# A change to a kernel

A Trainium2 kernel in raw Bass. Each change is traced through the code before it is run; then its result is given, and at the end why.

## The inputs

From the reference program:

~~~python
D_MODEL = 1024
BATCH = 1
SEQ = 2048
DEPTH = 1
DEC_BATCH = 8
DEC_SEQ = 1
PAST_LEN = 16384
PAGE_SIZE = 128
D_MIX = D_MODEL
W_A = D_MIX // 2
H_A = 4
DH_A = W_A // H_A
W_B = D_MIX - W_A
G_B = 4
DG_B = W_B // G_B
CHUNK_B = 128
MLSTM_CHUNK = 128
CONV_W = 4
QK_W = 2 * W_A
D_IN = QK_W + 2 * W_A + 2 * H_A + 2 * W_B
SPLIT_POINTS = (QK_W, QK_W + W_A, QK_W + 2 * W_A, QK_W + 2 * W_A + H_A, QK_W + 2 * W_A + 2 * H_A, QK_W + 2 * W_A + 2 * H_A + W_B)
N_GROUPS = 4
EXPERTS_PER_GROUP = 8
N_EXPERTS = N_GROUPS * EXPERTS_PER_GROUP
TOP_K_IN_GROUP = 2
D_FF_EXPERT = D_MODEL // 2
MOE_BLOCK = 128
PLE_DIM = 256
EPS = 1e-6
kernel_name = 'hymba_mlstm_chunkmlp_hmoe_step'
_drawn_inputs = setup_inputs
def setup_inputs(seed: int = 0) -> dict:
    key = jax.random.key(seed)
    ks = iter(jax.random.split(key, 48))
    def nrm(shape, scale):
        return scale * jax.random.normal(next(ks), shape, jnp.float32)
    def gain(shape):
        return 1.0 + nrm(shape, 0.05)
    f_bias = jnp.linspace(3.0, 6.0, H_A, dtype=jnp.float32)[None, :] + nrm((DEPTH, H_A), 0.1)
    return {
        'x_prompt': nrm((BATCH, SEQ, D_MODEL), 1.0),
        'x_sample': nrm((DEC_BATCH, DEC_SEQ, D_MODEL), 1.0),
        'state_C': nrm((DEPTH, DEC_BATCH, H_A, DH_A, DH_A), 0.3),
        'state_n': nrm((DEPTH, DEC_BATCH, H_A, DH_A), 0.3),
        'state_m': jax.random.uniform(next(ks), (DEPTH, DEC_BATCH, H_A), jnp.float32, -1.0, 2.0),
        'state_conv': nrm((DEPTH, DEC_BATCH, CONV_W - 1, QK_W), 1.0),
        'p_prompt': nrm((DEPTH, BATCH, SEQ, PLE_DIM), 1.0),
        'p_sample': nrm((DEPTH, DEC_BATCH, DEC_SEQ, PLE_DIM), 1.0),
        'norm_mix_g': gain((DEPTH, D_MODEL)),
        'w_in': nrm((DEPTH, D_MODEL, D_IN), D_MODEL ** -0.5),
        'conv_w': nrm((DEPTH, CONV_W, QK_W), CONV_W ** -0.5),
        'conv_b': nrm((DEPTH, QK_W), 0.02),
        'b_igate': nrm((DEPTH, H_A), 0.1),
        'b_fgate': f_bias,
        'hnorm_g': gain((DEPTH, W_A)),
        'vnorm_g': gain((DEPTH, W_B)),
        'w_s': nrm((DEPTH, G_B, CHUNK_B, CHUNK_B), CHUNK_B ** -0.5),
        'b_s': 1.0 + nrm((DEPTH, G_B, CHUNK_B), 0.1),
        'w_out': nrm((DEPTH, D_MIX, D_MODEL), D_MIX ** -0.5),
        'norm_ffn_g': gain((DEPTH, D_MODEL)),
        'router_g_w': nrm((DEPTH, D_MODEL, N_GROUPS), D_MODEL ** -0.5),
        'router_g_b': nrm((DEPTH, N_GROUPS), 0.01),
        'router_e_w': nrm((DEPTH, D_MODEL, N_EXPERTS), D_MODEL ** -0.5),
        'router_e_b': nrm((DEPTH, N_EXPERTS), 0.01),
        'w1': nrm((DEPTH, N_EXPERTS, D_MODEL, D_FF_EXPERT), D_MODEL ** -0.5),
        'w3': nrm((DEPTH, N_EXPERTS, D_MODEL, D_FF_EXPERT), D_MODEL ** -0.5),
        'w2': nrm((DEPTH, N_EXPERTS, D_FF_EXPERT, D_MODEL), D_FF_EXPERT ** -0.5),
        'w_ple': nrm((DEPTH, PLE_DIM, D_MODEL), PLE_DIM ** -0.5),
        'ple_norm_g': gain((DEPTH, D_MODEL)),
        'w_ple_gate': nrm((DEPTH, D_MODEL, D_MODEL), D_MODEL ** -0.5),
        'final_norm_g': gain((D_MODEL,)),
    }
def setup_inputs(seed=0):
    import zlib
    import numpy as np
    out = dict(_drawn_inputs(seed))
    spreads = {}
    factors = {'router_g_b': 8.0, 'router_e_b': 4.867}
    for name, (base, spread) in spreads.items():
        noise = np.random.default_rng([zlib.crc32(name.encode()), seed]).standard_normal(out[name].shape)
        drawn = base * np.exp(spread * noise) if base else spread * noise
        out[name] = __import__('jax').numpy.asarray(drawn.astype(out[name].dtype))
    for name, factor in factors.items():
        out[name] = (out[name] * factor).astype(out[name].dtype)
    return out
~~~

## The kernel

This version passes the check below. Parts that the changes do not touch are left out, as marked.

~~~python
from contextlib import ExitStack
import concourse.bass as bass
from concourse import mybir
F32 = mybir.dt.float32
F32R = mybir.dt.float32r
I32 = mybir.dt.int32
ALU = mybir.AluOpType
ACT = mybir.ActivationFunctionType
AX = mybir.AxisListType.X
P = 128
D = 1024
KD = D // P
SEQ = 2048
NT = SEQ // P
NS = 8
NTILE = NT + 1
# ... lines 17 to 22 left out
NE = NG * EPG
FF = 512
KF = FF // P
CAP = SEQ + P
TAIL = 32
# ... lines 28 to 30 left out
TABLE = 36
SPARES = 12
# ... lines 33 to 35 left out
PARTS = 3
SLOTS = 4
PART = KD * FF
PIECE = 2 * 512
PIECES = PART // PIECE
RING = 5
# ... lines 42 to 45 left out
RH = PART // 2
# ... lines 47 to 52 left out
class Steps:
    def __init__(self, eng, sem, tile, per_tile):
        self.eng, self.sem, self.per = eng, sem, per_tile
        self.base = tile * per_tile
        self.n = 0
    def do(self, ins):
        ins.then_inc(self.sem, 1)
        self.n += 1
    def settle(self):
        self.eng.wait_ge(self.sem, self.base + self.n)
    def end(self):
        assert self.n == self.per, (self.sem, self.n)
def program(nc, a, o):
    with ExitStack() as whole:
        def sem(name):
            return whole.enter_context(nc.semaphore(name))
        def dram(name, shape, dt=F32):
            return nc.dram_tensor(name, shape, dt, kind="Internal").ap()
        def keep(name, shape, dt=F32):
            return whole.enter_context(nc.sbuf_tensor(name, shape, dt))
# ... lines 73 to 84 left out
        ident = keep("ident", [P, P])
        ones = keep("ones", [P, P])
        lead = keep("lead", [P, 2, NTILE])
        place = keep("place", [P, 2, NTILE])
# ... lines 89 to 95 stand in the diff
        entry = keep("entry", [P, 1], I32)
        w_hi = [keep(f"w_hi{s}", [P, PART], F32R) for s in range(2)]
        w_lo = [keep(f"w_lo{s}", [P, PART], F32R) for s in range(2)]
        shared = keep("shared", [P, RING * PIECE + P])
# ... lines 100 to 103 left out
        raw_loaded = [[sem(f"raw_loaded{m}_{c}") for c in range(2)] for m in range(PARTS)]
        rows_loaded = sem("rows_loaded")
        entry_loaded = sem("entry_loaded")
        hi_ready = sem("hi_ready")
        spare_filled = sem("spare_filled")
        def hold(pool, semaphore, value):
            pool.wait_ge(semaphore, value)
            pool.sem_inc(turn, 1)
        with ExitStack() as body:
            w_hi.append(body.enter_context(nc.sbuf_tensor("w_hi2", [P, PART], F32R)))
            w_lo.append(body.enter_context(nc.sbuf_tensor("w_lo2", [P, PART], F32R)))
            with ExitStack() as mix_scope:
                def sb(name, shape, dt=F32):
                    return mix_scope.enter_context(nc.sbuf_tensor(name, shape, dt))
# ... lines 118 to 125 left out
                rank32 = sb("rank32", [P, NE])
# ... lines 127 to 138 left out
                def own_sem(name):
                    owned.append(nc.alloc_semaphore(name=name))
# ... lines 141 to 163 left out
                def pairs(bank):
# ... lines 165 to 215 left out
                with ExitStack() as one_scope:
                    def s1(name, shape, dt=F32):
                        return one_scope.enter_context(nc.sbuf_tensor(name, shape, dt))
# ... lines 219 to 347 left out
                            def step(t):
                                if at(t, NT - 2):
                                    load_x(t + 3)
                                if at(t, NT - 1):
                                    keep_x(t + 2)
                                if not isinstance(t, int) or t > 0:
                                    keep_ha(t - 1)
                                if not isinstance(t, int):
                                    sp_.dma_start(y_dram[bass.ds(t * SPARE + NE * P + 2 * TAIL - 2 * SPARE, SPARE), :], x_rows[0:SPARE, :]
                                                  ).then_inc(spare_filled, 16)
# ... lines 358 to 554 left out
                            def copy(out, in_):
                                return act.activation(out, in_, ACT.Copy)
# ... lines 557 to 563 left out
                            def x_halves(n, r=P):
                                act.wait_ge(x_tp, n + 1)
                                if not isinstance(n, int) or n > 0:
                                    act.wait_ge(x_kept, 32 * n)
                                for half in range(2):
                                    copy(x_hi[:, 4 * half:4 * half + 4, 0:r], heads(T[half])[:, :, 0:r]).then_inc(x_hi_ready, 1)
# ... lines 570 to 924 left out
                            def step(t):
                                if not isinstance(t, int) or t > 0:
                                    rstd_heads(t - 1)
                                hold(pool, dm_exp, t + 1)
                                pool.tensor_tensor(dm[:, :, :], dm[:, :, :], tri_c[:, :].unsqueeze(1).to_broadcast([P, H, P]), ALU.mult).then_inc(dm_ready, 1)
                                if at(t, NT - 2):
                                    rstd_x(t + 3)
# ... lines 932 to 949 left out
                with ExitStack() as two_scope:
                    def s2(name, shape, dt=F32):
                        return two_scope.enter_context(nc.sbuf_tensor(name, shape, dt))
# ... lines 953 to 1046 left out
                    with nc.Block() as block:
                        @block.sync
                        def _(sp_):
# ... lines 1050 to 1138 left out
                            sp_.wait_ge(d_out, 32)
                            sp_.wait_ge(vn_ready, NTILE)
# ... lines 1141 to 1148 stand in the diff
                            sp_.wait_ge(hn_stored, 16 * NTILE)
                            sp_.wait_ge(v_out, 16)
# ... lines 1151 to 1244 left out
                        def _(act):
                            def copy(out, in_):
                                return act.activation(out, in_, ACT.Copy)
# ... lines 1248 to 1337 left out
                                act.activation(d_o8, d_o8, ACT.Tanh, scale=0.5).then_inc(d_act, 1)
# ... lines 1339 to 1344 stand in the diff
                            def norm_h(u, r):
# ... lines 1346 to 1349 left out
                                STT(hn[0:r, :], h_sb[0:r, :], stat[0:r, 9:10], gffn_b[0:r, :], ALU.mult, ALU.mult).then_inc(hn_ready, 1)
# ... lines 1351 to 1535 left out
                            tails, tailed, among, others, at, apart = (rt[:, k, :] for k in range(6))
# ... lines 1537 to 1539 left out
                            tl = lambda k: dve.wait_ge(rank_steps, k)
                            TS(blk[:, 0, 0:NE], POS, float(TAIL - 1 - P), None, ALU.add).then_inc(rank_steps, 1)
                            tl(1)
                            TS(blk[:, 1, 0:NE], blk[:, 0, 0:NE], 5, None, ALU.arith_shift_right).then_inc(rank_steps, 1)
                            tl(2)
                            TS(tails, blk[:, 1, 0:NE], 0.0, None, ALU.max).then_inc(rank_steps, 1)
# ... lines 1546 to 1613 stand in the diff
                            def gelu_squares(u, r, between=None):
# ... lines 1615 to 1638 left out
                            def do(ins):
                                ins.then_inc(d_steps, 1)
                                n[0] += 1
                            def settle():
                                hold(pool, d_steps, n[0])
                            TT = lambda out, a0, a1, op: pool.tensor_tensor(out, a0, a1, op)
                            TS = lambda out, a0, s0, s1_, op0, op1=None: (pool.tensor_scalar(out, a0, s0, s1_, op0, op1) if op1 else
# ... lines 1646 to 1703 left out
                            def step(u, r, r_next, r_last, sample=None):
                                if past(u, 0):
                                    rstd_h(u - 1, r_last)
                                if past(u, 1):
                                    scatter(u - 2, P)
                                def between():
                                    if past(u, 1):
                                        next_tokens(u - 2)
                                    if sample:
                                        sample()
                                if r_next:
                                    gelu_squares(u + 1, r_next, between)
                                else:
                                    between()
# ... lines 1718 to 1724 left out
                            scatter(NT - 1, P)
# ... lines 1726 to 1733 stand in the diff
                            hold(pool, entry_loaded, 16)
                            pool.indirect_dma_start(out=hn, out_offset=None, in_=hn_dram[0:NT * P + NS, :],
                                                    in_offset=bass.IndirectOffsetOnAxis(ap=entry[:, 0:1], axis=0)).then_inc(rows_loaded, 16)
            lo_ready = sem("lo_ready")
            w1_lo = sem("w1_lo")
            gate_lo = sem("gate_lo")
# ... lines 1740 to 1743 left out
            p_in = [shared[:, 3 * D + b * PLE:3 * D + (b + 1) * PLE] for b in range(2)]
            fing_b = shared[:, 4 * D:5 * D]
            p_rows = a["p_prompt"][0].rearrange("b s d -> (b s) d")
            with ExitStack() as expert_scope:
# ... lines 1748 to 1754 stand in the diff
                tanh_h = eb("tanh_h", [P, FF])
                up = eb("up", [P, FF])
                hid = eb("hid", [P, FF])
                hidT_hi = eb("hidT_hi", [P, KF, P], F32R)
# ... lines 1759 to 1764 stand in the diff
                hidT_t = eb("hidT_t", [P, P])
                y_t = eb("y_t", [P, D // TILES])
                entry_t = eb("entry_t", [TAIL, 1], I32)
                hot = shared[:, PART:PART + 2 * NTILE * NE].rearrange("p (w u e) -> p w u e", w=2, u=NTILE)
# ... lines 1769 to 1782 left out
                def expert_at(eng, s):
                    return entry_of(eng, 2, s, NE - 1)
                def span(eng, s):
                    return entry_of(eng, 0, s, MAXT - 1), entry_of(eng, 1, s, MAXT)
                def bounds(eng):
                    at_ = lambda k, low, top: eng.value_load(ends_of[0:1, k:k + 1], min_val=low, max_val=top)
                    return at_(0, 2, NE - 1), at_(1, 4, NE + 1), at_(2, NE - 1, NE + 2)
                def each_step(eng, ends, step):
                    pairs, tails, last = ends
# ... lines 1792 to 1800 left out
                def first_step(s):
                    return isinstance(s, int) and s == 0
# ... lines 1803 to 1808 left out
                raw_next = [sem(f"raw_next{c}") for c in range(2)]
# ... lines 1810 to 1817 left out
                def wait_lo(eng, s, m, c):
                    if m == 0 and c == 1:
                        eng.wait_ge(w1_lo, s + 1)
                    else:
                        eng.wait_ge(lo_ready, 5 * s + (1, 2 + c, 4 + c)[m])
# ... lines 1823 to 1869 stand in the diff
                            sp_.dma_start(p_in[b], p_rows[b * P:(b + 1) * P, :]).then_inc(pp_sem[b], 16)
                    @block.gpsimd
                    def _(pool):
                        def load_list(s):
                            x = expert_at(pool, s)
                            hold(pool, rows_loaded, 16 * s)
                            pool.dma_start(entry[:, :], list_dram[bass.ds(x * CAP, P), :]).then_inc(entry_loaded, 16)
# ... lines 1877 to 1882 left out
                        def gather_tail(i, at):
                            at = nc.s_assert_within(at, P, NE * CAP - TAIL, skip_runtime_bounds_check_because="a tail begins behind its expert's first rows")
# ... lines 1885 to 1898 left out
                        def step(s, tailed, last=False, apart=2):
                            if last:
                                return
                            if tailed:
                                mine, after = expert_at(pool, s + 1), expert_at(pool, s + apart)
                                first, end = span(pool, s + 1)
                            gather(s + 1)
                            if tailed:
                                with pool.Fori(first, end) as i:
                                    left = nc.s_assert_within(end - i - 1, 0, 127, skip_runtime_bounds_check_because="i runs from first to end - 1")
                                    more = (left + 127) >> 7
# ... lines 1910 to 1914 left out
                        ends = bounds(pool)
# ... lines 1916 to 1930 left out
                    def _(pe):
# ... lines 1932 to 1941 left out
                        def down(n, k):
                            wh, wl, cols = w_down(w_hi), w_down(w_lo), slice(n * 512, (n + 1) * 512)
                            begun = pe.matmul(Y[n][:, :], hidT_hi[:, k, :], wh[:, k, cols], start=(k == 0), stop=False)
                            pe.matmul(Y[n][:, :], hidT_hi[:, k, :], wl[:, k, cols], start=False, stop=False)
                            return begun, pe.matmul(Y[n][:, :], hidT_lo[:, k, :], wh[:, k, cols], start=False, stop=(k == KF - 1))
                        def ready_down(s):
                            if not first_step(s):
# ... lines 1949 to 1955 stand in the diff
                                    pe.wait_ge(*raw_in(s + 1, m, c))
                            pe.wait_ge(t_x_in, i + 1)
                            w13 = raw13[:, :].rearrange("p (m k n) -> p m k n", m=2, k=KD)
                            for k in range(KD):
                                for q in range(TILES):
# ... lines 1961 to 1969 stand in the diff
                            tail_transposes()
                            for c in range(2):
                                pe.wait_ge(*raw_in(s + 1, 2, c))
                            pe.wait_ge(t_y_in, i + 1)
                            pe.wait_ge(t_hidT_in, i + 1)
                            w2 = raw2[:, :].rearrange("p (k n) -> p k n", k=KF)
                            width = D // TILES
                            for k in range(KF):
                                for q in range(TILES):
                                    ins = pe.matmul(DOWN_T[q * TAIL:(q + 1) * TAIL, :], hidT_t[:, k * TAIL:(k + 1) * TAIL],
                                                    w2[:, k, q * width:(q + 1) * width], start=(k == 0), stop=(k == KF - 1))
                            ins.then_inc(t_down_mm, 1)
# ... lines 1982 to 1991 stand in the diff
                                ins.then_inc(done, 1)
                            if first_step(s):
                                pe.wait_ge(t_rows, 16)
                                tail_transposes()
                            for n in range(2):
                                if not last:
                                    transposes(s + 1, n)
                                if n == 0:
                                    if tailed:
                                        first, end = span(pe, s + 1)
# ... lines 2002 to 2007 left out
                            if tailed:
# ... lines 2009 to 2018 stand in the diff
                                begun, ended = down(1, k)
# ... lines 2020 to 2028 stand in the diff
                        def copy(out, in_):
                            return act.activation(out, in_, ACT.Copy)
                        def x_halves(e):
                            act.wait_ge(xe_tp, e + 1)
                            for n in range(2):
                                copy(x_hi[:, 4 * n:4 * n + 4, :], quarter(T[n])).then_inc(xe_hi_ready, 1)
# ... lines 2035 to 2042 stand in the diff
                        def tail(i, s):
# ... lines 2044 to 2046 left out
                            copy(hidT_t[:, :], HID_T).then_inc(t_hidT_in, 1)
# ... lines 2048 to 2055 left out
                        def y_halves(s):
                            act.wait_ge(y_stored, 16 * s)
                            for n, done in enumerate((tails_done, y1_mm)):
                                act.wait_ge(done, s)
                                copy(y_sb[:, n * 512:(n + 1) * 512], Y[n][:, :]).then_inc(y_in, 1)
                        def y_out(s):
                            mine = entry_of(act, 0, s - 1, MAXT)
                            row = nc.s_assert_within(mine * TAIL + s * P - P, 0, (NSTEP - 1) * P + MAXT * TAIL,
                                                     skip_runtime_bounds_check_because="first is at most MAXT and s at most NSTEP")
# ... lines 2065 to 2071 stand in the diff
                            if not first_step(s):
                                y_out(s)
                            if tailed:
                                first, end = span(act, s + 1)
# ... lines 2076 to 2078 left out
                            if first_step(s):
                                tail_x(0)
                            for n in range(2):
                                act.wait_ge(hid_tp, 2 * s + n + 1)
# ... lines 2083 to 2099 stand in the diff
                        act.wait_ge(t_stored, total * 16 + 16)
                        act.wait_ge(y_stored, ends[2] * 16 + 32)
                        act.sem_inc(turn, 1)
                    @block.vector
                    def _(dve):
                        STT = dve.scalar_tensor_tensor
                        def x_halves(e):
                            for n in range(2):
                                dve.wait_ge(xe_hi_ready, 2 * e + n + 1)
                                dve.tensor_tensor(x_lo[:, 4 * n:4 * n + 4, :], quarter(T[n]), x_hi[:, 4 * n:4 * n + 4, :].bitcast(F32),
                                                  ALU.subtract).then_inc(xe_lo_ready, 1)
                        def split(s, m, halves=(0, 1), signal=lo_ready):
                            for c in halves:
                                cols = slice(c * RH, (c + 1) * RH)
                                dve.wait_ge(hi_ready, 6 * s + 2 * m + c + 1)
                                dve.tensor_tensor(w_lo[m][:, cols], raw_of(s, m)[:, cols], w_hi[m][:, cols].bitcast(F32),
                                                  ALU.subtract).then_inc(signal, 1)
                        def tail(i):
                            dve.wait_ge(t_tanh, i + 1)
                            STT(up_t[:, :], tanh_t[:, :], 1.0, UP_T[:, 0:P], ALU.add, ALU.mult).then_inc(t_up, 1)
                            dve.wait_ge(t_up, i + 1)
                            STT(hid_t[:, :], up_t[:, :], 0.5, UP_T[:, P:2 * P], ALU.mult, ALU.mult).then_inc(t_hid, 1)
# ... lines 2122 to 2143 stand in the diff
                                choices_rows()
                            dve.wait_ge(tanh_done, s + 1)
                            STT(up[:, :], tanh_h[:, :], 1.0, H1[:, :], ALU.add, ALU.mult).then_inc(up_done, 1)
                            dve.wait_ge(up_done, s + 1)
                            dve.wait_ge(h3_mm, s + 1)
                            for n in range(2):
                                cols = slice(K_OF[n][0] * P, K_OF[n][1] * P)
                                STT(hid[:, cols], up[:, cols], 0.5, H3[:, cols], ALU.mult, ALU.mult).then_inc(hid_ready, 1)
                            for n in range(2):
                                dve.wait_ge(hidT_hi_ready, 2 * s + n + 1)
                                ks = slice(*K_OF[n])
                                dve.tensor_tensor(hidT_lo[:, ks, :], parts_of(AT[n], n), hidT_hi[:, ks, :].bitcast(F32),
# ... lines 2156 to 2171 stand in the diff
            h_in = [sb(f"h_in{b}", [P, D]) for b in range(2)]
            y1 = [sb(f"y1_{b}", [P, D]) for b in range(2)]
# ... lines 2174 to 2214 left out
            with nc.Block() as block:
                y_out = o["y_p"].rearrange("b s d -> (b s) d")
                @block.sync
                def _(sp_):
                    def load_h(t, b, r):
                        sp_.dma_start(h_in[b][0:r, :], h_dram[bass.ds(t * P, r), :]).then_inc(hp_sem[b], 16)
                    def load(t, b, r):
                        load_h(t, b, r)
                        src = p_rows[bass.ds(t * P, P), :] if r == P else a["p_sample"][0].rearrange("b s d -> (b s) d")
                        sp_.dma_start(p_in[b][0:r, :], src).then_inc(pp_sem[b], 16)
# ... lines 2225 to 2414 left out
~~~

## The check

Each version is built for the chip and then run in the instruction-level simulator with its race detector on. The run must end, and the outputs must be finite and agree with the reference within bounds. A version can fail by a data race, a semaphore race, a deadlock, NaN or inf, wrong values, a read of memory that it has not written, or a refusal by the build. The simulator fills memory that was never written with NaN and refuses most reads of bytes that still belong to an earlier tile. The race detector takes semaphore waits and drains, with what follows from them, as order. Queue order serves between TensorE's matmuls and transposes, except in the row-tile case below; on another engine it does not order a compute instruction's write after an earlier compute instruction's read, whatever the distance. It also counts as data races, when nothing orders them, two engines on one PSUM bank and 32-partition quadrant, reads included; two matmuls from different row tiles of one tiling mode into one bank and quadrant; and two Pool instructions in which different Q7 cores both read or both write the same 16 partitions, the cores being counted from each operand's start partition. A wait on an engine's compute instruction covers its earlier compute instructions. Most reads of SBUF or PSUM bytes last written under another tensor's name are refused, padding included.

## Change 1, to the kernel above

~~~diff
--- before.py
+++ after.py
@@ -89,7 +89,7 @@
         wtok = keep("wtok", [P, 2, NTILE])
         seen = keep("seen", [P, NE])
         blk = keep("blk", [P, 3, TABLE], I32)
-        ends_of = keep("ends_of", [P, 4], I32)
+        ends_of = keep("ends_of", [P, 5], I32)
         yrow = keep("yrow", [P, 2, NTILE], I32)
         neghalf = keep("neghalf", [P, 32])
         ecap = keep("ecap", [P, NE])
@@ -1141,8 +1141,9 @@
                             sp_.dma_start(o["v_s"][0].rearrange("b s (h c) -> (b s) h c", h=H), vn[0:NS, :, :]).then_inc(v_out, 16)
                             keep_hn(NT, NS)
                             sp_.wait_ge(log_mm, NTILE)
-                            sp_.wait_ge(rank_steps, 30)
-                            expert = sp_.value_load(blk[0:1, 2, 0:1], min_val=0, max_val=NE - 1)
+                            sp_.wait_ge(rank_steps, 8)
+                            expert = sp_.value_load(ends_of[0:1, 4:5], min_val=0, max_val=NE - 1)
+                            sp_.wait_ge(entry_loaded, 16)
                             for c in range(2):
                                 load_first(expert, c)
                             sp_.wait_ge(h_stored, 16 * NTILE)
@@ -1339,6 +1340,8 @@
                             tiles(step, {0: sample_gates, 1: sample_exps, 12: sample_squares})(act)
                             hn_halves(NT, NS)
                             routing_exps(NT, NS)
+                            act.wait_ge(raw_loaded[0][0], 16)
+                            copy(w_hi[0][:, 0:RH], shared[:, 0:RH]).then_inc(hi_ready, 1)
                         @block.vector
                         def _(dve):
                             TT, TS, STT = dve.tensor_tensor, dve.tensor_scalar, dve.scalar_tensor_tensor
@@ -1546,68 +1549,68 @@
                             tl(3)
                             TS(tailed, tails, 1.0, None, ALU.min).then_inc(rank_steps, 1)
                             tl(4)
+                            STT(apart, tailed, 64.0, number[:, 0:NE], ALU.mult, ALU.add).then_inc(rank_steps, 1)
+                            tl(5)
+                            dve.tensor_reduce(at_step[:, 7:8], apart, AX, ALU.min).then_inc(rank_steps, 1)
+                            tl(6)
+                            TS(ends_of[:, 4:5], at_step[:, 7:8], -1.0, None, ALU.add).then_inc(rank_steps, 1)
                             dve.tensor_tensor_scan(others, ones[:, 0:NE], tailed, 0.0, ALU.mult, ALU.add).then_inc(rank_steps, 1)
-                            tl(5)
+                            tl(8)
                             TT(among, others, tailed, ALU.subtract).then_inc(rank_steps, 1)
-                            TS(at_step[:, 0:1], others[:, NE - 1:NE], 2.0, -1.0, ALU.max, ALU.add).then_inc(rank_steps, 1)
+                            TS(at_step[:, 0:1], others[:, NE - 1:NE], 3.0, -2.0, ALU.max, ALU.add).then_inc(rank_steps, 1)
                             TS(at_step[:, 1:2], others[:, NE - 1:NE], -1.0, float(NE), ALU.mult, ALU.add).then_inc(rank_steps, 1)
-                            tl(8)
+                            tl(11)
                             TT(others, number[:, 0:NE], among, ALU.subtract).then_inc(rank_steps, 1)
                             TS(at_step[:, 1:2], at_step[:, 1:2], 4.0, -3.0, ALU.max, ALU.add).then_inc(rank_steps, 1)
-                            tl(10)
+                            STT(tails, tails, 64.0, number[:, 0:NE], ALU.mult, ALU.add).then_inc(rank_steps, 1)
+                            tl(14)
                             TT(at_step[:, 2:3], at_step[:, 1:2], at_step[:, 0:1], ALU.min).then_inc(rank_steps, 1)
-                            tl(11)
+                            tl(15)
                             TT(at_step[:, 3:4], at_step[:, 1:2], at_step[:, 2:3], ALU.subtract).then_inc(rank_steps, 1)
                             TS(at, among, at_step[:, 2:3], None, ALU.add).then_inc(rank_steps, 1)
                             TT(at_step[:, 6:7], at_step[:, 1:2], at_step[:, 0:1], ALU.add).then_inc(rank_steps, 1)
-                            tl(14)
+                            tl(18)
                             TS(apart, others, 2.0, at_step[:, 3:4], ALU.mult, ALU.subtract).then_inc(rank_steps, 1)
                             STT(at, among, 2.0, at, ALU.mult, ALU.min).then_inc(rank_steps, 1)
                             TS(at_step[:, 4:5], at_step[:, 3:4], 2.0, None, ALU.add).then_inc(rank_steps, 1)
-                            TS(at_step[:, 6:7], at_step[:, 6:7], 3.0, None, ALU.add).then_inc(rank_steps, 1)
-                            tl(18)
+                            TS(at_step[:, 6:7], at_step[:, 6:7], 4.0, None, ALU.add).then_inc(rank_steps, 1)
+                            tl(22)
                             STT(apart, apart, -3.0, others, ALU.add, ALU.max).then_inc(rank_steps, 1)
                             TS(at, at, at_step[:, 3:4], 4.0, ALU.add, ALU.add).then_inc(rank_steps, 1)
                             STT(at_step[:, 5:6], at_step[:, 2:3], 2.0, at_step[:, 4:5], ALU.mult, ALU.add).then_inc(rank_steps, 1)
-                            tl(21)
+                            tl(25)
                             TT(at, at, apart, ALU.subtract).then_inc(rank_steps, 1)
-                            tl(22)
+                            tl(26)
                             TT(at, at, tailed, ALU.mult).then_inc(rank_steps, 1)
-                            tl(23)
-                            TT(at, at, apart, ALU.add).then_inc(rank_steps, 1)
-                            tl(24)
-                            TT(placed[0], at.unsqueeze(1).to_broadcast([P, TABLE, NE]), number[:, :].unsqueeze(2).to_broadcast([P, TABLE, NE]), ALU.is_equal).then_inc(rank_steps, 1)
-                            tl(25)
-                            TT(placed[1], placed[0], number[:, 0:NE].unsqueeze(1).to_broadcast([P, TABLE, NE]), ALU.mult).then_inc(rank_steps, 1)
-                            tl(26)
+                            tl(27)
+                            TT(seen[:, :], at, apart, ALU.add).then_inc(rank_steps, 1)
+                            tl(28)
+                            TT(placed[0], seen[:, :].unsqueeze(1).to_broadcast([P, TABLE, NE]), number[:, :].unsqueeze(2).to_broadcast([P, TABLE, NE]), ALU.is_equal).then_inc(rank_steps, 1)
+                            tl(29)
+                            TT(placed[1], placed[0], tails.unsqueeze(1).to_broadcast([P, TABLE, NE]), ALU.mult).then_inc(rank_steps, 1)
+                            tl(30)
                             dve.tensor_reduce(step_of[:, 0, :], placed[1], AX, ALU.add).then_inc(rank_steps, 1)
-                            tl(27)
-                            TS(blk[:, 2, :], step_of[:, 0, :], -1.0, 0.0, ALU.add, ALU.max).then_inc(rank_steps, 1)
+                            tl(31)
+                            dve.tensor_copy(blk[:, 0, :], step_of[:, 0, :]).then_inc(rank_steps, 1)
+                            TS(step_of[:, 2, :], number[:, :], at_step[:, 6:7], 0.0, ALU.subtract, ALU.is_ge).then_inc(rank_steps, 1)
+                            tl(33)
+                            TS(blk[:, 1, :], blk[:, 0, :], 6, None, ALU.arith_shift_right).then_inc(rank_steps, 1)
                             dve.tensor_copy(ends_of[:, 0:3], at_step[:, 4:7]).then_inc(rank_steps, 1)
                             TS(ends_of[:, 3:4], at_step[:, 6:7], -1.0, None, ALU.add).then_inc(rank_steps, 1)
-                            tl(30)
-                            TT(placed[1], placed[0], tails.unsqueeze(1).to_broadcast([P, TABLE, NE]), ALU.mult).then_inc(rank_steps, 1)
-                            TS(step_of[:, 2, :], number[:, :], at_step[:, 6:7], 1.0, ALU.subtract, ALU.is_ge).then_inc(rank_steps, 1)
-                            tl(32)
-                            dve.tensor_reduce(step_of[:, 1, :], placed[1], AX, ALU.add).then_inc(rank_steps, 1)
-                            tl(33)
+                            tl(36)
+                            TS(step_of[:, 1, :], blk[:, 1, :], 0.0, None, ALU.max).then_inc(rank_steps, 1)
+                            tl(37)
+                            STT(step_of[:, 0, :], step_of[:, 1, :], -64.0, step_of[:, 0, :], ALU.mult, ALU.add).then_inc(rank_steps, 1)
                             TT(step_of[:, 1, :], step_of[:, 1, :], step_of[:, 2, :], ALU.max).then_inc(rank_steps, 1)
-                            tl(34)
+                            tl(39)
+                            TS(blk[:, 2, :], step_of[:, 0, :], -1.0, 0.0, ALU.add, ALU.max).then_inc(rank_steps, 1)
                             dve.tensor_tensor_scan(step_of[:, 2, :], ones[:, 0:TABLE], step_of[:, 1, :], 0.0, ALU.mult, ALU.add).then_inc(rank_steps, 1)
-                            tl(35)
+                            tl(41)
                             TT(step_of[:, 1, :], step_of[:, 2, :], step_of[:, 1, :], ALU.subtract).then_inc(rank_steps, 1)
                             dve.tensor_copy(blk[:, 1, :], step_of[:, 2, :]).then_inc(rank_steps, 1)
-                            tl(37)
+                            tl(43)
                             dve.tensor_copy(blk[:, 0, :], step_of[:, 1, :]).then_inc(rank_steps, 1)
-                            STT(step_of[:, 0, :], number[:, :], float(P // TAIL), step_of[:, 1, :], ALU.mult, ALU.add).then_inc(rank_steps, 1)
-                            TS(seen[:, :], rank32[:, :], float(CAP), float(-P), ALU.mult, ALU.add).then_inc(rank_steps, 1)
-                            tl(40)
-                            TT(placed[1], placed[0], step_of[:, 0, :].unsqueeze(2).to_broadcast([P, TABLE, NE]), ALU.mult).then_inc(rank_steps, 1)
-                            tl(41)
-                            dve.tensor_reduce(at, placed[1].rearrange("p s e -> p e s"), AX, ALU.add).then_inc(rank_steps, 1)
-                            tl(42)
-                            STT(seen[:, :], at, float(TAIL), seen[:, :], ALU.mult, ALU.add).then_inc(rank_steps, 1)
-                            tl(43)
+                            tl(44)
                             dve.wait_ge(hn_ready, NTILE)
                         @block.gpsimd
                         def _(pool):
@@ -1726,8 +1729,8 @@
                             pool.tensor_scalar(tok_last[:, :], tok[:, :], float(P), None, ALU.add).then_inc(tok_steps, 1)
                             scatter(NT, NS)
                             hold(pool, scattered, 32 * NTILE)
-                            hold(pool, rank_steps, 30)
-                            expert = pool.value_load(blk[0:1, 2, 0:1], min_val=0, max_val=NE - 1)
+                            hold(pool, rank_steps, 8)
+                            expert = pool.value_load(ends_of[0:1, 4:5], min_val=0, max_val=NE - 1)
                             pool.dma_start(entry[:, :], list_dram[bass.ds(expert * CAP, P), :]).then_inc(entry_loaded, 16)
                             hold(pool, hn_stored, 16 * NTILE)
                             hold(pool, hn_tp, NTILE)
@@ -1748,7 +1751,7 @@
                 def eb(name, shape, dt=F32):
                     return expert_scope.enter_context(nc.sbuf_tensor(name, shape, dt))
                 raw13 = eb("raw13", [P, 2 * PART])
-                raw2 = shared[:, 0:PART]
+                raw2 = eb("raw2", [P, PART])
                 rows_in = shared[:, PART:PART + D]
                 x_pair = eb("x_pair", [P, 2, KD, P], F32R)
                 x_hi, x_lo = x_pair[:, 0], x_pair[:, 1]
@@ -1759,6 +1762,7 @@
                 hidT_lo = eb("hidT_lo", [P, KF, P], F32R)
                 y_sb = eb("y_sb", [P, D])
                 rowbase = eb("rowbase", [P, 2, NTILE])
+                number, base, placed = eb("step_number", [P, TABLE]), eb("base", [P, TABLE]), eb("placed", [P, TABLE, NE])
                 rows_t = eb("rows_t", [TAIL, D])
                 xT_t = eb("xT_t", [P, KD, TAIL])
                 tanh_t, up_t, hid_t = tanh_h[:, 0:P], up[:, 0:P], up[:, P:2 * P]
@@ -1823,47 +1827,55 @@
                 with nc.Block() as block:
                     @block.sync
                     def _(sp_):
-                        def load(x, m, sems):
+                        def load(x, m, c):
                             kc = (KF if m == 2 else KD) // 2
                             into = raw2 if m == 2 else raw13[:, m * PART:(m + 1) * PART]
+                            sp_.dma_start(into[:, c * RH:(c + 1) * RH].rearrange("p (k n) -> p k n", k=kc),
+                                          a[("w1", "w3", "w2")[m]][0, bass.ds(x, 1), c * kc * P:(c + 1) * kc * P, :].rearrange(
+                                              "a (k p) n -> p (a k) n", p=P)).then_inc(raw_loaded[m][c] if m else raw_next[c], 16)
+                        def load_gate(n, c):
+                            at_ = n * PART + c * RH
+                            sp_.dma_start(raw13[:, at_:at_ + RH].rearrange("p (k n) -> p k n", k=KD // 2),
+                                          a["w_ple_gate"][0, c * D // 2:(c + 1) * D // 2, n * 512:(n + 1) * 512].rearrange("(k p) n -> p k n", p=P)
+                                          ).then_inc((raw_loaded[1] if n else raw_next)[c], 16)
+                        def step(s, tailed, last=False):
+                            x1 = expert_at(sp_, s + 1)
                             for c in range(2):
-                                sp_.dma_start(into[:, c * RH:(c + 1) * RH].rearrange("p (k n) -> p k n", k=kc),
-                                              a[("w1", "w3", "w2")[m]][0, bass.ds(x, 1), c * kc * P:(c + 1) * kc * P, :].rearrange(
-                                                  "a (k p) n -> p (a k) n", p=P)).then_inc(sems[c], 16)
-                        def load_gate(n):
-                            for c in range(2):
-                                at_ = n * PART + c * RH
-                                sp_.dma_start(raw13[:, at_:at_ + RH].rearrange("p (k n) -> p k n", k=KD // 2),
-                                              a["w_ple_gate"][0, c * D // 2:(c + 1) * D // 2, n * 512:(n + 1) * 512].rearrange("(k p) n -> p k n", p=P)
-                                              ).then_inc((raw_loaded[1] if n else raw_next)[c], 16)
-                        def step(s, more):
-                            x1 = expert_at(sp_, s + 1)
-                            wait_lo(sp_, s, 1, 1)
-                            load(x1, 1, raw_loaded[1])
-                            wait_lo(sp_, s, 2, 1)
-                            load(x1, 2, raw_loaded[2])
-                            x2 = expert_at(sp_, s + 2) if more else None
-                            sp_.wait_ge(tails_done, s + 1)
-                            if more:
-                                load(x2, 0, raw_next)
-                            else:
-                                load_gate(0)
-                        x0, x1 = expert_at(sp_, 0), expert_at(sp_, 1)
-                        end = bounds(sp_)[2]
-                        late_one = sp_.value_load(ends_of[0:1, 3:4], min_val=NE - 2, max_val=NE + 1)
-                        sp_.wait_ge(spare_filled, 16 * SPARES)
-                        load(x0, 1, raw_loaded[1])
-                        load(x1, 0, raw_next)
-                        sp_.wait_ge(lo_ready, 1)
-                        sp_.wait_ge(w1_lo, 1)
-                        load(x0, 2, raw_loaded[2])
-                        step(0, True)
-                        with sp_.Fori(1, late_one) as s:
+                                wait_lo(sp_, s, 2, c)
+                                load(x1, 2, c)
+                            x2 = None if last else expert_at(sp_, s + 2)
+                            if tailed:
+                                sp_.wait_ge(tails_done, s + 1)
+                            for m in range(2):
+                                for c in range(2):
+                                    if m or not tailed:
+                                        wait_lo(sp_, s + 1, m, c)
+                                    if last:
+                                        load_gate(m, c)
+                                    else:
+                                        load(x2, m, c)
+                        x0 = expert_at(sp_, 0)
+                        for c in range(2):
+                            load(x0, 1, c)
+                        x1 = expert_at(sp_, 1)
+                        for c in range(2):
+                            load(x0, 2, c)
+                        for c in range(2):
+                            load(x1, 0, c)
+                        for c in range(2):
+                            wait_lo(sp_, 0, 1, c)
+                            load(x1, 1, c)
+                        pairs, tails = bounds(sp_)[0:2]
+                        near_end = sp_.value_load(ends_of[0:1, 3:4], min_val=NE - 2, max_val=NE + 1)
+                        step(0, False)
+                        with sp_.Fori(1, pairs) as s:
+                            step(s, False)
+                        with sp_.Fori(pairs, tails, 2) as s:
                             step(s, True)
-                        step(late_one, False)
-                        wait_lo(sp_, end, 1, 1)
-                        load_gate(1)
-                        sp_.wait_ge(tails_done, end + 1)
+                            step(s + 1, False)
+                        with sp_.Fori(tails, near_end) as s:
+                            step(s, True)
+                        step(near_end, True, True)
                         sp_.dma_start(w_ple, a["w_ple"][0].rearrange("(k p) n -> p k n", p=P)).then_inc(late_loaded, 16)
                         sp_.dma_start(pleg_b, a["ple_norm_g"][0, :].partition_broadcast(P)).then_inc(late_loaded, 16)
                         for b in range(2):
@@ -1949,7 +1961,12 @@
                                 pe.wait_ge(y_in, 2 * s)
                             for c in range(2):
                                 wait_lo(pe, s, 2, c)
-                            pe.wait_ge(hidT_lo_ready, 2 * s + 2)
+                        def down_first(s):
+                            ready_down(s)
+                            for k in range(KF):
+                                if k < 2:
+                                    pe.wait_ge(hidT_lo_ready, 2 * s + 1 + k)
+                                down(0, k)
                         def tail(i, s):
                             for m in range(2):
                                 for c in range(2):
@@ -1961,9 +1978,7 @@
                                     ins = pe.matmul(UP_T[q * TAIL:(q + 1) * TAIL, :].rearrange("p (m n) -> p m n", m=2), xT_t[:, k, :],
                                                     w13[:, :, k, q * P:(q + 1) * P], start=(k == 0), stop=(k == KD - 1))
                             ins.then_inc(t_up_mm, 1)
-                            ready_down(s)
-                            for k in range(KF):
-                                down(0, k)
+                            down_first(s)
                             pe.wait_ge(t_rows, 16 * i + 32)
                             pe.wait_ge(t_hid, i + 1)
                             pe.transpose(HID_T, hid_t[:, :], ident[:, :]).then_inc(t_hid_tp, 1)
@@ -1982,10 +1997,10 @@
                         def step(s, tailed, last=False):
                             pe.wait_ge(xe_lo_ready, 2 * s + 2)
                             for m, (bank, done) in enumerate(((H1, h1_mm), (H3, h3_mm))):
-                                for c in range(2):
-                                    wait_lo(pe, s, m, c)
                                 wh, wl = w_up(w_hi, m), w_up(w_lo, m)
                                 for k in range(KD):
+                                    if k % (KD // 2) == 0:
+                                        wait_lo(pe, s, m, k // (KD // 2))
                                     pe.matmul(bank[:, :], x_hi[:, k, :], wh[:, k, :], start=(k == 0), stop=False)
                                     pe.matmul(bank[:, :], x_hi[:, k, :], wl[:, k, :], start=False, stop=False)
                                     ins = pe.matmul(bank[:, :], x_lo[:, k, :], wh[:, k, :], start=False, stop=(k == KD - 1))
@@ -2009,10 +2024,8 @@
                                 with pe.Fori(first, end) as i:
                                     tail(i, s)
                             else:
-                                ready_down(s)
-                                for k in range(KF):
-                                    down(0, k)
-                            if not last:
+                                down_first(s)
+                            if tailed:
                                 for c in range(2):
                                     wait_lo(pe, s + 1, 0, c)
                             for k in range(KF):
@@ -2020,9 +2033,11 @@
                                 if k == 0:
                                     begun.then_inc(tails_done, 1)
                             ended.then_inc(y1_mm, 1)
-                        ends = bounds(pe)
+                            if tailed:
+                                pe.wait_ge(t_y_in, end + 1)
                         for n in range(2):
                             transposes(0, n)
+                        ends = bounds(pe)
                         each_step(pe, ends, step)
                     @block.scalar
                     def _(act):
@@ -2035,8 +2050,8 @@
                         def tail_x(i):
                             act.wait_ge(t_xtp, i + 1)
                             copy(xT_t[:, :, :], X_T.rearrange("p (k n) -> p k n", k=KD)).then_inc(t_x_in, 1)
-                        def split(s, m):
-                            for c in range(2):
+                        def split(s, m, halves=(0, 1)):
+                            for c in halves:
                                 act.wait_ge(*raw_in(s, m, c))
                                 cols = slice(c * RH, (c + 1) * RH)
                                 copy(w_hi[m][:, cols], raw_of(s, m)[:, cols]).then_inc(hi_ready, 1)
@@ -2065,7 +2080,6 @@
                             act.wait_ge(y_in, 2 * s)
                             act.dma_start(y_dram[bass.ds(row, P), :], y_sb[:, :]).then_inc(y_stored, 16)
                         def step(s, tailed, last=False):
-                            split(s, 1)
                             if not first_step(s):
                                 y_halves(s)
                             split(s, 2)
@@ -2083,17 +2097,18 @@
                                 copy(hidT_hi[:, slice(*K_OF[n]), :], parts_of(AT[n], n)).then_inc(hidT_hi_ready, 1)
                             if not last:
                                 x_halves(s + 1)
+                            split(s + 1, 1)
                             if tailed:
                                 with act.Fori(first, end) as i:
                                     tail(i, s)
                         act.sem_inc(t_stored, 16)
                         act.sem_inc(t_y_in, 1)
                         act.sem_inc(y_stored, 16)
+                        x_halves(0)
+                        split(0, 0, (1,))
+                        split(0, 1)
                         ends = bounds(act)
-                        x_halves(0)
-                        split(0, 0)
                         each_step(act, ends, step)
-                        split(ends[2] + 1, 1)
                         y_halves(ends[2] + 1)
                         y_out(ends[2] + 1)
                         total = entry_of(act, 1, ends[2], MAXT, 1)
@@ -2122,22 +2137,36 @@
                         def choices_rows():
                             TT = dve.tensor_tensor
                             dve.tensor_scalar(rowbase[:, :, :], lead[:, :, :], float(-CAP), float(NE * CAP), ALU.mult, ALU.add).then_inc(place_steps, 1)
-                            dve.wait_ge(place_steps, 1)
+                            dve.wait_ge(place_steps, 8)
                             TT(hot[:, :, :, :], rowbase[:, :, :].unsqueeze(3).to_broadcast([P, 2, NTILE, NE]),
                                ecap[:, :].unsqueeze(1).unsqueeze(1).to_broadcast([P, 2, NTILE, NE]), ALU.is_equal).then_inc(place_steps, 1)
-                            dve.wait_ge(place_steps, 2)
+                            dve.wait_ge(place_steps, 9)
                             TT(hot[:, :, :, :], hot[:, :, :, :], seen[:, :].unsqueeze(1).unsqueeze(1).to_broadcast([P, 2, NTILE, NE]),
                                ALU.mult).then_inc(place_steps, 1)
-                            dve.wait_ge(place_steps, 3)
+                            dve.wait_ge(place_steps, 10)
                             dve.tensor_reduce(rowbase[:, :, :], hot[:, :, :, :], AX, ALU.add).then_inc(place_steps, 1)
-                            dve.wait_ge(place_steps, 4)
-                            STT(yrow[:, :, :], rowbase[:, :, :], float(-NE * CAP), place[:, :, :], ALU.add, ALU.add).then_inc(place_steps, 1)
-                            dve.wait_ge(place_steps, 5)
+                            dve.wait_ge(place_steps, 11)
+                            STT(yrow[:, :, :], rowbase[:, :, :], 0.0, place[:, :, :], ALU.add, ALU.add).then_inc(place_steps, 1)
+                            dve.wait_ge(place_steps, 12)
+                        def rows_of_steps():
+                            def do(ins):
+                                ins.then_inc(place_steps, 1)
+                                n[0] += 1
+                                dve.wait_ge(place_steps, n[0])
+                            n, at = [0], seen[:, :]
+                            do(dve.tensor_tensor_scan(number[:, :], ones[:, 0:TABLE], ones[:, 0:TABLE], 0.0, ALU.mult, ALU.add))
+                            do(STT(base[:, :], number[:, :], float(P // TAIL), blk[:, 0, :], ALU.mult, ALU.add))
+                            do(dve.tensor_tensor(placed[:, :, :], at.unsqueeze(1).to_broadcast([P, TABLE, NE]),
+                                                 number[:, :].unsqueeze(2).to_broadcast([P, TABLE, NE]), ALU.is_equal))
+                            do(dve.tensor_tensor(placed[:, :, :], placed[:, :, :], base[:, :].unsqueeze(2).to_broadcast([P, TABLE, NE]), ALU.mult))
+                            do(dve.tensor_reduce(at, placed[:, :, :].rearrange("p s e -> p e s"), AX, ALU.add))
+                            do(dve.tensor_scalar(at, at, float(TAIL), float(-P), ALU.mult, ALU.add))
+                            do(dve.tensor_tensor(at, at, ecap[:, :], ALU.subtract))
                         def step(s, tailed, last=False):
-                            x_halves(s)
                             if tailed:
                                 first, end = span(dve, s + 1)
-                            split(s, 1)
+                            if first_step(s):
+                                rows_of_steps()
                             split(s, 2)
                             if last:
                                 dve.wait_ge(xe_tp, s + 1)
@@ -2156,16 +2185,21 @@
                                                   ALU.subtract).then_inc(hidT_lo_ready, 1)
                             if last:
                                 split(s + 1, 0, signal=gate_lo)
-                            else:
-                                split(s + 1, 0, (0,))
+                                split(s + 1, 1, signal=gate_lo)
+                                return
+                            split(s + 1, 0, (0,))
+                            x_halves(s + 1)
+                            split(s + 1, 1, (0,))
                             if tailed:
                                 with dve.Fori(first, end) as i:
                                     tail(i)
+                            split(s + 1, 1, (1,))
+                        split(0, 0, (0,))
+                        x_halves(0)
+                        split(0, 0, (1,), w1_lo)
+                        split(0, 1)
                         ends = bounds(dve)
-                        split(0, 0, (0,))
-                        split(0, 0, (1,), w1_lo)
                         each_step(dve, ends, step)
-                        split(ends[2] + 1, 1, signal=gate_lo)
         with ExitStack() as late:
             def sb(name, shape, dt=F32):
                 return late.enter_context(nc.sbuf_tensor(name, shape, dt))
~~~

### Trace

1. The hunks in order.
- `ends_of` goes from 4 to 5 columns.
- SP reads its first expert from `ends_of[0:1, 4:5]` after `rank_steps` 8, and also waits for `entry_loaded` 16.
- ACT fills `w_hi[0][:, 0:RH]` from `shared` inside the earlier block and increments `hi_ready`.
- The DVE rank chain is rewritten over `apart`, `at_step`, `others`, `tails`, `seen`, `step_of`, `blk` and `placed`. It ends at 44.
- Pool takes its expert from column 4.
- `raw2` becomes its own tensor. `number`, `base` and `placed` are added in the expert scope.
- SP loads are issued per half, with new loops over pairs and tails.
- PE gets `down_first`, waits per half, and a wait on `t_y_in`.
- ACT issues `split(s + 1, 1)` inside the step.
- DVE gets `rows_of_steps`, new `place_steps` numbers, and `x_halves` and `split` a step ahead.

2. Do the rank counts still match their waits? After `tl(4)`, `apart` is 5, the min reduce is 6, and `ends_of[:, 4:5]` and the scan are 7 and 8. Then come `tl(8)`: 9, 10, 11. `tl(11)`: 12, 13, 14. `tl(14)`: 15. `tl(15)`: 16 to 18. `tl(18)`: 19 to 22. `tl(22)`: 23 to 25. Singles follow: 26, 27, 28 (`seen`), 29 (`placed[0]`), 30 (`placed[1]`), 31 (reduce). `tl(31)`: 32, 33. `tl(33)`: 34, 35, 36. `tl(36)`: 37. `tl(37)`: 38, 39. `tl(39)`: 40, 41. `tl(41)`: 42, 43. `tl(43)`: 44. Every threshold equals the number issued, so none of these waits blocks.

3. Is column 4 settled when SP and Pool read it? It is increment 7 and both wait for 8. The later writes `ends_of[:, 0:3]` and `ends_of[:, 3:4]` do not touch it. `at_step[:, 7:8]` needs eight columns, and its declaration is left out.

4. Do neighbours inside one wait group conflict? Early groups:
- 7 reads `at_step` column 7, and 8 reads `ones` and `tailed` and writes `others`: disjoint.
- 9, 10 and 11 read `others` and write `among` and columns 0 and 1.
- 12 writes `others` only after `tl(11)`, which covers those three reads.
- 13 works in place on column 1. 14 works in place on `tails`, whose reader at 4 was waited for.
- 16, 17 and 18 write columns 3 and 6 and `at`, and read columns 0, 1 and 2.
- 19 reads `others` and column 3. 20 rewrites `at` from `among`. 21 writes column 4. 22 rewrites column 6. No write hits what another in the group reads.
- 23, 24 and 25 write `apart`, `at` and column 5: clean.

5. Later groups. 32 copies `step_of[:, 0, :]` to `blk[:, 0, :]`, and 33 writes `step_of[:, 2, :]`: separate. 34 reads `blk` row 0 and writes row 1, while 35 and 36 write `ends_of`: separate.

6. The group after `tl(37)` holds `STT(step_of[:, 0, :], step_of[:, 1, :], -64.0, step_of[:, 0, :], ALU.mult, ALU.add)` as 38. Directly behind it stands `TT(step_of[:, 1, :], step_of[:, 1, :], step_of[:, 2, :], ALU.max)` as 39. Instruction 38 reads all 36 columns of `step_of[:, 1, :]`, and 39 writes those same 36 columns. Does anything order the write after the read? `tl(37)` stands before both, and `tl(39)` after both. The `then_inc` of 38 is awaited by nobody before 39 starts.

7. Could queue order on the Vector engine serve? The Trainium skill's VectorE page describes a drain between operations, but says it is a start-to-start gap and not a data-visibility fence. The check states outright that off TensorE, queue order does not order a write after an earlier read. No explicit drain is printed between them. The pair is unordered on every schedule, and neither instruction lies in a branch or depends on the data.

8. Did the earlier version hold the same pair? It had `TT(step_of[:, 1, :], ..., ALU.max)` alone after `tl(33)`. Its `STT(step_of[:, 0, :], ...)` read row 1 after `tl(37)`, with no later write to row 1 in the printed chain. The conflict is new, made by adding the 64-fold unpacking next to the max.

9. Rest of the chain. 40 reads row 0. 41 writes row 2, last read by 39, which `tl(39)` covers. 42 writes row 1, read by 41, covered by `tl(41)`. 43 writes `blk` row 1, read by 37. 44 writes `blk` row 0, read by 34. All of these are covered.

10. Is `seen` used correctly? 28 writes it and 29 reads it. `rows_of_steps` later matches it against the step numbers, with a wait after each of seven instructions. `choices_rows` then increments 8 and waits for 8 up to 12. The counts agree.

11. Does the early ACT copy hang? SP needs `rank_steps` 8 and `entry_loaded` 16. Pool issues that DMA after its scatters and `rank_steps` 8. ACT waits for `raw_loaded[0][0]` 16, from `load_first`. None of these printed lines waits for ACT's new copy. `hi_ready` gets 1 there, and `split(0, 0, (1,))` and `split(0, 1)` add 2, 3 and 4, which matches `6 * s + 2 * m + c + 1`.

12. Does space close? `raw2` adds 16 KiB and `placed` 4.5 KiB. The weights take 96 KiB, `raw13` 32 KiB and `shared` about 20.5 KiB. The other tensors are not summed here, so no total is formed and a build refusal for space is not excluded.

13. SP loop in the expert block: step 0 is untailed and waits `wait_lo(0, 2, c)` before loading `w2` of expert 1 into `raw2`. For `w1` of step 2 it waits on the split of step 1. DVE issues `split(s + 1, 0, (0,))` and `split(s + 1, 1, ...)` in its own step, without needing those loads. No cycle shows in the printed part.

14. Weighing: the unordered read and write of `step_of[:, 1, :]` by rank instructions 38 and 39 is certain, and lies in the routing block before any expert work. The `at_step` width could only bring a refusal through unprinted lines, and the SBUF total is not formed here. The forecast is that the race detector reports two Vector accesses to `step_of` row 1 that nothing orders.

Verdict before the run: it fails with a data race (chance of passing: 5 in 100).

### Result

The version passed the check. It also gave the right result on a Trainium2 chip.

## Why change 1 passed

A near version failed with a data race:

~~~text
PsumBankConflict: PSUM bank conflict (core 0): PE WRITE(bank3) and the earlier Activation READ(bank3) both use PSUM bank 3, partitions 0-31, and nothing orders them: the earlier instruction is Activation instruction #664 and engine PE is only synchronized with Activation instructions through #662.
Prior Instruction I-8388 : ACT Activation wait:S[t_stored]>=R[Activation_tmp_8385] out=[dt.float32@y_t_set:[[256, 128], [1, 256]]] in=[dt.float32@bank3_set:[[512, 128], [1, 256]], 0, 1, 0] func=ActivationFunctionType.Copy  update:S[t_y_in]++1
[cut]
~~~

From that version to this one:

~~~diff
--- before.py
+++ after.py
@@ -2034,4 +2034,6 @@
                                     begun.then_inc(tails_done, 1)
                             ended.then_inc(y1_mm, 1)
+                            if tailed:
+                                pe.wait_ge(t_y_in, end + 1)
                         for n in range(2):
                             transposes(0, n)
~~~

The risk is the order around the expert tails. ACT formerly ran `split(s, 1)` at the start of a step, behind the previous step's tails. PE's `wait_lo` for `m == 1` therefore also covered ACT's tail copies, through `hi_ready` and `lo_ready`. Now `split(s + 1, 1)` stands before `tail(i, s)`, so its `hi_ready` no longer covers them. DVE's `split(s + 1, 1, (1,))` follows its own tails, whose only printed wait on ACT is `t_tanh`. That does not cover ACT's last copy, which increments `t_y_in` later.

The near version lacks only `pe.wait_ge(t_y_in, end + 1)` under `if tailed:`. Its message names ACT #664, a copy from bank 3 to `y_t` that updates `t_y_in`, against a later PE write; PE knew ACT only through #662. The PE instruction is not named; it is likely a matmul of the following step. The count fits: ACT seeds `t_y_in` with 1, and tails up to `end - 1` bring it to `end + 1`.

The rule, from the check and the skill's PSUM page, is that two engines on one bank and quadrant need an order. The simulator and the chip run passed. Why the detector accepts the rank pair 38/39 is shown by no message.

The trace in hindsight. The forecast was wrong. Steps 6 and 7 rested the verdict on `STT(step_of[:, 0, :], step_of[:, 1, :], ...)` followed by `TT(step_of[:, 1, :], ...)`. The read and overwrite are there, and no printed wait separates them, as the stated check rule would require; yet the run reported nothing. Step 7 also used the VectorE page's visibility warning, which concerns a read after a write. This pair is a write after a read; the page describes a normal start gap, and the PSUM page calls the VectorE queue strict FIFO. That makes harm on the chip unlikely, without being a stated guarantee. Step 14's forecast was too strong; the passing version contains the pair.

Step 1 listed the PE wait on `t_y_in`, but no later step analysed it. Step 13 examined SP loads and cycles only. Comparing the removed `split(s, 1)` with the new `split(s + 1, 1)` ahead of `tail(i, s)` would have shown which order was lost and that `end + 1` restores it.

To carry over. When a split that signals another engine is moved ahead of a loop of PSUM reads, list what its semaphore used to cover, and find the wait that now orders the last read before the next write to that bank. Keep a Vector write after read apart from the skill's warning about a read after write.
